# A change to a kernel

A Trainium2 kernel in Tile. Each change is traced through the code before it is run; then its result is given, and at the end why.

## The inputs

From the reference program:

~~~python
D_MODEL = 1024
BATCH = 1
SEQ = 512
DEPTH = 1
A_HEADS = 8
A_HEAD_DIM = 64
IDX_HEADS = 8
IDX_DIM = 64
TOPK_MAX = 256
Q_BLOCK = 128
ROPE_THETA = 10000.0
B_HEADS = 4
B_KEY_DIM = 128
B_VAL_DIM = 128
CONV_WIDTH = 4
CHUNK = 64
D_FF = 2816
MACARON_WEIGHT = 0.5
DEEPNORM_ALPHA = (2.0 * DEPTH) ** 0.25
DEEPNORM_BETA = (8.0 * DEPTH) ** -0.25
LN_EPS = 1e-5
RMS_EPS = 1e-6
N_MOD = 9
MIX_WIDTH = A_HEADS * A_HEAD_DIM + B_HEADS * B_VAL_DIM
IN_SPLITS = (A_HEADS * A_HEAD_DIM, A_HEAD_DIM, A_HEAD_DIM,
             IDX_HEADS * IDX_DIM, IDX_DIM, IDX_HEADS,
             B_HEADS * B_KEY_DIM, B_HEADS * B_KEY_DIM, B_HEADS * B_VAL_DIM,
             B_HEADS * B_VAL_DIM, B_HEADS, B_HEADS)
IN_WIDTH = sum(IN_SPLITS)
CONV_CH = 2 * B_HEADS * B_KEY_DIM + B_HEADS * B_VAL_DIM
kernel_name = "hymba_dsa_gdn_macaron_deepnorm_adaln"
~~~

The reference program's inputs, by name, type and shape:

~~~text
x: float32 [1, 512, 1024]
c: float32 [1, 1024]
positions: int32 [1, 512]
w_ada: float32 [1, 1024, 9216]
b_ada: float32 [1, 9216]
ffn1_w1: float32 [1, 1024, 2816]
ffn1_w3: float32 [1, 1024, 2816]
ffn1_w2: float32 [1, 2816, 1024]
ln1_g: float32 [1, 1024]
ln1_b: float32 [1, 1024]
w_in: float32 [1, 1024, 3280]
conv_w: float32 [1, 4, 1536]
a_log: float32 [1, 4]
dt_bias: float32 [1, 4]
dn_norm_g: float32 [1, 128]
w_out: float32 [1, 1024, 1024]
ln2_g: float32 [1, 1024]
ln2_b: float32 [1, 1024]
ffn2_w1: float32 [1, 1024, 2816]
ffn2_w3: float32 [1, 1024, 2816]
ffn2_w2: float32 [1, 2816, 1024]
ln3_g: float32 [1, 1024]
ln3_b: float32 [1, 1024]
~~~

## The kernel

This version passes the check below. Parts that the changes do not touch are left out, as marked.

~~~python
import heapq
import math
from contextlib import ExitStack
import numpy as np
import concourse.bass as bass
import concourse.tile as tile
from concourse import mybir
from concourse._compat import with_exitstack
F32 = mybir.dt.float32
F32R = mybir.dt.float32r
I32 = mybir.dt.int32
AF = mybir.ActivationFunctionType
ALU = mybir.AluOpType
P = 128
T = 512
D = 1024
KD = D // P
DFF = 2816
NF = DFF // P
G0 = 3
NBIG, NW, NRAW = 70, 4, 5
ALPHA = 2.0 ** 0.25
LN_EPS = 1e-5
RMS_EPS = 1e-6
NEG = -1.0e30
GONE = -3.0e38
PI = 3.1415925
SH1, SC1, G1, SH2, SC2, G2, SH3, SC3, G3 = range(9)
ADA_ORDER = (G1, SH2, SC2, G2, SH3, SC3, G3)
PAR = {}
# ... lines 31 to 35 left out
NPAR = _n
CST = {}
# ... lines 38 to 41 left out
NCST = _n
# ... lines 43 to 45 left out
    def put(name, a):
        c[:, CST[name][0]:CST[name][1]] = a
# ... lines 48 to 57 left out
def cols(v):
    return np.asarray(v).reshape(-1, P).T
# ... lines 60 to 72 left out
    def put(name, a):
        par[:, PAR[name][0]:PAR[name][1]] = a
# ... lines 75 to 109 left out
class Tile_:
    def __init__(s, pool, shape, dtype, tag, name, limit):
        s.pool, s.shape, s.dtype, s.tag, s.name, s.limit = pool, tuple(shape), dtype, tag, name, limit
        s.real = None
        s.width = int(np.prod(shape[1:]))
        s.log = []
        s.ops = []
    def get(s):
        if s.real is None:
            s.real = s.pool.tile(list(s.shape), s.dtype, tag=s.tag, name=s.name)
        return s.real
    def view(s):
        dims, st = [], 1
        for n in reversed(s.shape):
            dims.append((st, n))
            st *= n
        return View(s, (), 0, dims[::-1], s.dtype)
class View:
    def __init__(s, tile_, chain, off, dims, dtype):
        s.tile, s.chain, s.off, s.dims, s.dtype = tile_, chain, off, dims, dtype
    shape = property(lambda s: tuple(n for _, n in s.dims))
    def _new(s, step, off=None, dims=None, dtype=None):
        return View(s.tile, s.chain + (step,), s.off if off is None else off,
                    s.dims if dims is None else dims, dtype or s.dtype)
# ... lines 134 to 146 left out
    def bitcast(s, dtype):
        return s._new(("bitcast", dtype), dtype=dtype)
    def unsqueeze(s, ax):
        return s._new(("unsqueeze", ax), dims=s.dims[:ax] + [(0, 1)] + s.dims[ax:])
    def broadcast_to(s, shape):
        dims = [(st if n == m else 0, m) for (st, n), m in zip(s.dims, shape)]
        return s._new(("broadcast_to", list(shape)), dims=dims)
    def rearrange(s, pattern, **kw):
        left, right = pattern.split("->")
        def parse(x):
            res, group = [], None
            for w in x.replace("(", " ( ").replace(")", " ) ").split():
                if w == "(":
                    group = []
                elif w == ")":
                    res.append(group)
                    group = None
                elif group is not None:
                    group.append(w)
                else:
                    res.append([w])
            return res
        names = {}
        for grp, (st, n) in zip(parse(left), s.dims):
            known = 1
            for w in grp:
                known *= kw.get(w, 1)
            sizes = [kw.get(w, n // known) if len(grp) > 1 else n for w in grp]
            for w, m in zip(reversed(grp), reversed(sizes)):
                names[w] = (st, m)
                st *= m
        dims = []
        for grp in parse(right):
            st, n = names[grp[-1]]
            for w in reversed(grp[:-1]):
                n *= names[w][1]
            dims.append((st, n))
        return s._new(("rearrange", pattern, kw), dims=dims)
    def box(s):
        w = s.tile.width
        p0, c0 = divmod(s.off, w)
        p1, c1 = p0, c0
# ... lines 189 to 197 left out
    def free(s):
        n = 1
        for _, m in s.dims[1:]:
            n *= m
        return n
    def real(s):
        a = s.tile.get()
        for step in s.chain:
            if step[0] == "get":
                a = a[step[1]]
            elif step[0] == "rearrange":
                a = a.rearrange(step[1], **step[2])
            else:
                a = getattr(a, step[0])(step[1])
        return a
# ... lines 213 to 216 left out
    def __init__(s, g, name):
        s.g, s.name = g, name
    def __getattr__(s, meth):
        return lambda *a, **k: s.g.add(s.name, meth, a, k)
SILU_SET, EXP_SET = 1, 2
class Graph:
    def __init__(s, tc):
        s.tc, s.nc = tc, tc.nc
        s.ops = []
        for n in ("vector", "scalar", "gpsimd", "tensor", "sync"):
            setattr(s, n, Engine(s, n))
        s.boost = 0
        s.pe, s.ahead = [], 130
        s.limits = {}
    def tile(s, pool, shape, dtype, tag, name, limit=None):
        t = Tile_(pool, shape, dtype, tag, name, limit)
        if limit:
            s.limits[tag] = limit
        return t.view()
    def ext(s, ap):
        t = Tile_(None, ap.shape, ap.dtype, None, "ext", None)
        t.real = ap
        return t.view()
    def add(s, eng, meth, a, k):
        o = Op()
        o.i, o.eng, o.meth, o.args, o.kw = len(s.ops), eng, meth, a, k
        vs = [x for x in a if isinstance(x, View)]
        outs = vs[:1]
        ins = vs[1:]
        if meth == "tensor_tensor_reduce":
            outs.append(ins.pop())
        for key, x in k.items():
            if isinstance(x, View):
                (outs if key == "accum_out" else ins).append(x)
        o.outs, o.ins = outs, ins
        deps = set()
        for v, wr in [(x, False) for x in ins] + [(x, True) for x in outs]:
            t = v.tile
            if t.pool is None:
                continue
            b = v.box()
            if t.tag == "p":
                b = (0, P - 1, 0, t.width - 1)
            keep = []
            for (oo, ob, ow) in t.log:
                over = ob[0] <= b[1] and b[0] <= ob[1] and ob[2] <= b[3] and b[2] <= ob[3]
                if over and (wr or ow) and oo is not o:
                    deps.add(oo)
                    if wr and b[0] <= ob[0] and ob[1] <= b[1] and b[2] <= ob[2] and ob[3] <= b[3]:
                        continue
                keep.append((oo, ob, ow))
            keep.append((o, b, wr))
            t.log = keep
            t.ops.append(o)
        deps.discard(o)
        if not deps and any(v.tile.tag == "t" for v in outs) and len(s.pe) > s.ahead:
            deps.add(s.pe[-s.ahead])
        if eng == "tensor":
            s.pe.append(o)
        o.deps = deps
        o.tiles = {v.tile for v in ins + outs if v.tile.pool is not None}
        s.price(o)
        o.prio = o.i - s.boost
        o.users = []
        s.ops.append(o)
        return o
    def price(s, o):
# ... lines 284 to 318 left out
        else:
# ... lines 320 to 325 left out
            o.cost = max(c, 0.07)
    def order(s):
        for o in s.ops:
            o.ndep, o.ready = len(o.deps), 0.0
# ... lines 330 to 349 left out
        done = [False] * len(s.ops)
# ... lines 351 to 433 left out
        s.makespan = max(o.end for o in s.ops)
        return res
    def emit(s, seq):
        real = lambda x: x.real() if isinstance(x, View) else x
        with s.tc.manual_schedule():
            for o in seq:
                getattr(getattr(s.nc, o.eng), o.meth)(*[real(x) for x in o.args],
                                                      **{k: real(v) for k, v in o.kw.items()})
class Build:
    def __init__(s, ctx, tc, d, out, dbg=None):
        s.g = s.nc = Graph(tc)
        s.d = {k: s.g.ext(v) for k, v in d.items()}
        s.out = s.g.ext(out)
        s.dbg = {k: s.g.ext(v) for k, v in (dbg or {}).items()}
        pool = lambda n, b, **k: ctx.enter_context(tc.tile_pool(name=n, bufs=b, **k))
        s.const = pool("const", 1)
        s.big = pool("big", NBIG)
        s.wr = pool("wr", NW)
        s.wraw = pool("wraw", NRAW)
        s.dram = pool("dram", 1, space=bass.MemoryType.DRAM)
        s.small = pool("small", 10)
        s.acc = pool("acc", 3)
        s.ps = pool("ps", 8, space=bass.MemoryType.PSUM)
        s.uid = 0
    def name(s, n):
        s.uid += 1
        return f"{n}_{s.uid}"
    def t(s, n="t", dt=F32):
        return s.g.tile(s.big, [P, T], dt, "t", s.name(n), NBIG)
    def bank(s, n="p"):
        return s.g.tile(s.ps, [P, T], F32, "p", s.name(n), 8)
    def sm(s, w, n="sm", tag=None, dt=F32):
        big = w > 64
        return s.g.tile(s.acc if big else s.small, [P, w], dt, tag or f"s{w}", s.name(n), 3 if big else 10)
    def keep(s, w, n, dt=F32):
        return s.g.tile(s.const, [P, w], dt, n, n)
    def c_(s, name):
        a, b = CST[name]
        return s.cst[:, a:b]
    def p_(s, name, i=None):
        a, b = PAR[name]
        return s.par[:, a:b] if i is None else s.par[:, a + i:a + i + 1]
    def split(s, src, n="x"):
        nc = s.nc
        hi, lo = s.t(n + "h", F32R), s.t(n + "l", F32R)
        nc.scalar.activation(hi, src, AF.Copy)
        nc.vector.tensor_sub(lo, src, hi.bitcast(F32))
        return hi, lo
    def wload(s, src, n):
        nc = s.nc
        raw = s.g.tile(s.wraw, [P, 1024], F32, "raw", s.name("raw"), NRAW)
        nc.sync.dma_start(raw[:, :n], src)
        return raw
    def weights(s, src, n):
        nc = s.nc
        raw = s.wload(src, n)
        hi = s.g.tile(s.wr, [P, 1024], F32R, "hi", s.name("hi"), NW)
        nc.scalar.activation(hi[:, :n], raw[:, :n], AF.Copy)
        lo = s.g.tile(s.wr, [P, 1024], F32R, "lo", s.name("lo"), NW)
        nc.vector.tensor_sub(lo[:, :n], raw[:, :n], hi[:, :n].bitcast(F32))
        return hi, lo
    def mm3(s, out, wh, wl, xh, xl, start, stop):
        mm = s.nc.tensor.matmul
        mm(out, wh, xh, start=start, stop=False)
        mm(out, wh, xl, start=False, stop=False)
        mm(out, wl, xh, start=False, stop=stop)
    def setup(s):
        nc = s.nc
        s.par = s.keep(NPAR, "par")
        s.cst = s.keep(NCST, "cst")
        nc.gpsimd.dma_start(s.par, s.d["par"])
        nc.gpsimd.dma_start(s.cst, s.d["cst"])
        s.sc = s.keep(8, "silu_c")
        nc.scalar.activation(s.sc, s.p_("c"), AF.Silu)
        s.mod = {}
    def ada(s, ch):
        nc = s.nc
        acc = s.sm(256, "acc")
        av = acc.rearrange("p (g c) -> p g c", g=2)
        for q in range(2):
            raw = s.wload(s.d["wada"][2 * ch + q], 1024).rearrange("p (g k c) -> p g k c", g=2, k=4)
            for k in range(4):
                col = s.sc[:, 4 * q + k:4 * q + k + 1]
                if q == k == 0:
                    nc.vector.tensor_scalar(av, raw[:, :, 0, :], col, None, op0=ALU.mult)
                else:
                    nc.vector.scalar_tensor_tensor(av, raw[:, :, k, :], col, av, op0=ALU.mult, op1=ALU.add)
        pp = s.bank("ada")
        for g in range(2):
            nc.tensor.matmul(pp[:, g:g + 1], acc[:, g * P:(g + 1) * P], s.c_("ones")[:, 0:1], start=True, stop=True)
        if ch < 8:
            m = s.keep(2, f"mod1_{ch}")
            nc.vector.tensor_add(m, pp[:, 0:2], s.p_("bada")[:, 2 * ch:2 * ch + 2])
            s.mod[SH1, ch], s.mod[SC1, ch] = m[:, 0:1], m[:, 1:2]
            nc.vector.tensor_scalar(m[:, 1:2], m[:, 1:2], 1.0, None, op0=ALU.add)
        else:
            v, q = ADA_ORDER[(ch - 8) // 4], (ch - 8) % 4
            if q == 0:
                s.mod[v] = s.keep(8, f"mod_{v}")
            nc.vector.tensor_add(s.mod[v][:, 2 * q:2 * q + 2], pp[:, 0:2], s.p_("bada")[:, 2 * ch:2 * ch + 2])
    def ada_some(s, n):
        for _ in range(n):
            if s.ada_next < 36:
                s.ada(s.ada_next)
                s.ada_next += 1
    def glu(s, p1, p3):
        nc = s.nc
        a = s.t("sil")
        nc.scalar.activation(a, p1, AF.Silu)
        nc.vector.tensor_mul(a, a, p3)
        return s.split(a, "h")
    def first_group(s, src, us, halves):
        banks = [s.bank("g") for _ in range(6)]
        skew = 3 if len(halves) > 1 else 0
        ws = {}
        def go(k, c0, c1):
            uh, ul = us(k)
            for b in range(6):
                wh, wl = ws[k](b)
                s.mm3(banks[b][:, c0:c1], wh, wl, uh[:, c0:c1], ul[:, c0:c1],
                      k == 0 and c0 == 0, k == KD - 1 and c1 == T)
        for k in range(KD + skew):
            if k < KD:
                us(k)
                if skew and k < 2:
                    ws[k] = s.weights_big(src[k])
                else:
                    ws[k] = s.weights_of(src[k])
                go(k, *halves[0])
            if skew and k >= skew:
                go(k - skew, *halves[1])
                del ws[k - skew]
        return banks
    def weights_of(s, src):
        wh, wl = s.weights(src, 768)
        return lambda b: (wh[:, b * P:(b + 1) * P], wl[:, b * P:(b + 1) * P])
    def weights_big(s, src):
        nc = s.nc
        ts = []
        for o, n in ((0, 512), (512, 256)):
            raw = s.t("wb")
            nc.sync.dma_start(raw[:, :n], src[:, o:o + n])
            hi, lo = s.t("wbh", F32R), s.t("wbl", F32R)
            nc.scalar.activation(hi[:, :n], raw[:, :n], AF.Copy)
            nc.vector.tensor_sub(lo[:, :n], raw[:, :n], hi[:, :n].bitcast(F32))
            ts.append((hi, lo))
        def get(b):
            hi, lo = ts[b // 4]
            o = (b % 4) * P
            return hi[:, o:o + P], lo[:, o:o + P]
        return get
    def ffn(s, n, us, halves, ada_plan, res):
        nc = s.nc
        hs = []
        banks = s.first_group(s.d[f"f{n}a"], us, halves)
        banks = [banks[2 * g:2 * g + 2] for g in range(G0)]
        for p1, p3 in banks:
            hs.append(s.glu(p1, p3))
        for f in range(NF - G0):
            p1, p3 = s.bank("p1"), s.bank("p3")
            for b, pb in enumerate((p1, p3)):
                wh, wl = s.weights(s.d[f"f{n}b"][2 * f + b], 1024)
                for k in range(KD):
                    uh, ul = us(k)
                    o = k * P
                    s.mm3(pb, wh[:, o:o + P], wl[:, o:o + P], uh, ul, k == 0, k == KD - 1)
            hs.append(s.glu(p1, p3))
            s.ada_some(ada_plan(f))
        for dt in range(KD):
            src = s.d[f"f{n}c"][dt]
            ws = [s.weights(src[:, q * 1024:min(q * 1024 + 1024, NF * P)], min(1024, NF * P - q * 1024)) for q in range(3)]
            for c0, c1 in halves_of(dt):
                y = s.bank("y")
                for f in range(NF):
                    wh, wl = ws[f // 8]
                    o = (f % 8) * P
                    s.mm3(y[:, c0:c1], wh[:, o:o + P], wl[:, o:o + P], hs[f][0][:, c0:c1], hs[f][1][:, c0:c1],
                          f == 0, f == NF - 1)
                res(dt, y, c0, c1)
            s.ada_some(ada_plan(100 + dt))
    def rsqrt(s, v, w, n=3):
        nc = s.nc
        y, t, nv = s.sm(w, "rs"), s.sm(w, "rs"), s.sm(w, "rs")
        yi = y.bitcast(I32)
        nc.vector.tensor_scalar(yi, v.bitcast(I32), 1, None, op0=ALU.logical_shift_right)
        nc.vector.tensor_scalar(yi, yi, -1, 0x5F3759DF, op0=ALU.mult, op1=ALU.add)
        nc.vector.tensor_scalar(nv, v, -0.5, None, op0=ALU.mult)
        for _ in range(n):
            nc.vector.tensor_mul(t, y, y)
            nc.vector.tensor_mul(t, t, nv)
            nc.vector.scalar_tensor_tensor(y, t, 1.5, y, op0=ALU.add, op1=ALU.mult)
        return y
    def ln_begin(s):
        s.s1, s.s2 = s.t("s1"), s.t("s2")
        s.rs = {}
    def ln_add(s, dt, r, c0, c1):
        nc = s.nc
        s.rs[dt] = r
        if dt == 0:
            nc.gpsimd.tensor_copy(s.s1, r)
            nc.scalar.activation(s.s2, r, AF.Square)
            return
        last = dt == KD - 1
        sq = s.t("sq")
        nc.scalar.activation(sq[:, c0:c1], r[:, c0:c1], AF.Square)
        e = nc.vector if last else nc.gpsimd
        e.tensor_add(s.s1[:, c0:c1], s.s1[:, c0:c1], r[:, c0:c1])
        e.tensor_add(s.s2[:, c0:c1], s.s2[:, c0:c1], sq[:, c0:c1])
    def ln_stats(s, c0, c1):
        nc = s.nc
        n = (c1 - c0) // P
        st = s.bank("st")
        for i in range(n):
            for j, src in enumerate((s.s1, s.s2)):
                nc.tensor.matmul(st[:, j * n + i:j * n + i + 1], src[:, c0 + i * P:c0 + (i + 1) * P],
                                 s.c_("ones")[:, 0:1], start=True, stop=True)
        m = s.sm(2 * n, "m")
        nc.vector.tensor_scalar(m, st[:, 0:2 * n], 1.0 / D, None, op0=ALU.mult)
        v = s.sm(n, "v")
        nc.vector.tensor_mul(v, m[:, 0:n], m[:, 0:n])
        nc.vector.tensor_sub(v, m[:, n:2 * n], v)
        nc.vector.tensor_scalar(v, v, 0.0, LN_EPS, op0=ALU.max, op1=ALU.add)
        y = s.rsqrt(v, n)
        rows = s.bank("rows")
        for j, src in enumerate((m, y)):
            for i in range(n):
                nc.tensor.matmul(rows[:, (j * n + i) * P:(j * n + i + 1) * P],
                                 src[:, i:i + 1].broadcast_to([P, P]), s.c_("ident"), start=True, stop=True)
        return rows[:, 0:n * P], rows[:, n * P:2 * n * P]
def halves_of(dt):
    return ((0, 256), (256, 512)) if dt == KD - 1 else ((0, 512),)
ALL = ((0, 512),)
HALF = ((0, 256), (256, 512))
def body(s):
    nc = s.nc
    s.setup()
    s.ada_next = 8
    xs, u1 = [], [None] * KD
    def us1(k):
        if u1[k] is None:
            xs.append(s.t("x"))
            nc.gpsimd.dma_start(xs[k], s.d["xT"][k])
            s.ada(k)
            u = s.t("u")
            nc.vector.tensor_scalar(u, xs[k], s.mod[SC1, k], s.mod[SH1, k], op0=ALU.mult, op1=ALU.add)
            u1[k] = s.split(u, "u")
        return u1[k]
    s.ln_begin()
    g1h = s.keep(8, "g1h")
    def res1(dt, y, c0, c1):
        if c0 == 0:
            if dt == 0:
                nc.vector.tensor_scalar(g1h, s.mod[G1], 0.5, None, op0=ALU.mult)
            if dt == 3:
                angles(s)
            nc.gpsimd.tensor_scalar(xs[dt], xs[dt], ALPHA, None, op0=ALU.mult)
        r = xs[dt]
        nc.vector.scalar_tensor_tensor(r[:, c0:c1], y[:, c0:c1], g1h[:, dt:dt + 1], xs[dt][:, c0:c1],
                                       op0=ALU.mult, op1=ALU.add)
        s.ln_add(dt, r, c0, c1)
    s.ffn(1, us1, ALL, lambda f: 1 if f < 100 else 2, res1)
    def ln_apply(g, b, sc, sh, need_u=True):
        A, B, C, E = (s.keep(8, f"ln_{n}_{s.uid}") for n in "ABCE")
        if need_u:
            nc.vector.scalar_tensor_tensor(A, sc, 1.0, g, op0=ALU.add, op1=ALU.mult)
            nc.vector.scalar_tensor_tensor(B, sc, 1.0, b, op0=ALU.add, op1=ALU.mult)
            nc.vector.tensor_add(B, B, sh)
            nc.vector.tensor_scalar(C, g, ALPHA, None, op0=ALU.mult)
            nc.vector.tensor_scalar(E, b, ALPHA, None, op0=ALU.mult)
        rs = s.rs
        us = [(s.t("uh", F32R), s.t("ul", F32R)) for _ in range(KD)] if need_u else None
        for c0, c1 in HALF:
            mean, rstd = s.ln_stats(c0, c1)
            for k in range(KD):
                z = rs[k][:, c0:c1]
                nc.vector.tensor_sub(z, z, mean)
                nc.vector.tensor_mul(z, z, rstd)
                if need_u:
                    u = s.t("u")[:, c0:c1]
                    nc.vector.tensor_scalar(u, z, A[:, k:k + 1], B[:, k:k + 1], op0=ALU.mult, op1=ALU.add)
                    nc.scalar.activation(us[k][0][:, c0:c1], u, AF.Copy)
                    nc.vector.tensor_sub(us[k][1][:, c0:c1], u, us[k][0][:, c0:c1].bitcast(F32))
                    nc.gpsimd.tensor_scalar(z, z, C[:, k:k + 1], E[:, k:k + 1], op0=ALU.mult, op1=ALU.add)
                else:
                    nc.vector.tensor_scalar(z, z, g[:, k:k + 1], b[:, k:k + 1], op0=ALU.mult, op1=ALU.add)
                    nc.gpsimd.dma_start(s.out[k][:, c0:c1], z)
        return us
    u2 = ln_apply(s.p_("ln1g"), s.p_("ln1b"), s.mod[SC2], s.mod[SH2])
    if "x1" in s.dbg:
        for k in range(KD):
            nc.gpsimd.dma_start(s.dbg["x1"][k], s.rs[k])
    xs = [s.rs[k] for k in range(KD)]
    att, dno = mixer(s, u2)
    u2 = None
    s.ln_begin()
    def res2(dt, y, c0, c1):
        r = xs[dt]
        nc.vector.scalar_tensor_tensor(r[:, c0:c1], y[:, c0:c1], s.mod[G2][:, dt:dt + 1], r[:, c0:c1],
                                       op0=ALU.mult, op1=ALU.add)
        s.ln_add(dt, r, c0, c1)
    ks = att + dno
    for dt in range(KD):
        wh, wl = s.weights(s.d["wout"][dt], 1024)
        for c0, c1 in halves_of(dt):
            y = s.bank("y")
            for k in range(KD):
                s.mm3(y[:, c0:c1], wh[:, k * P:(k + 1) * P], wl[:, k * P:(k + 1) * P],
                      ks[k][0][:, c0:c1], ks[k][1][:, c0:c1], k == 0, k == KD - 1)
            res2(dt, y, c0, c1)
    att = dno = ks = None
    u3 = ln_apply(s.p_("ln2g"), s.p_("ln2b"), s.mod[SC3], s.mod[SH3])
    if "x2" in s.dbg:
        for k in range(KD):
            nc.gpsimd.dma_start(s.dbg["x2"][k], s.rs[k])
    xs3 = [s.rs[k] for k in range(KD)]
    s.ln_begin()
    g3h = s.keep(8, "g3h")
    def res3(dt, y, c0, c1):
        if dt == 0:
            nc.vector.tensor_scalar(g3h, s.mod[G3], 0.5, None, op0=ALU.mult)
        r = xs3[dt]
        nc.vector.scalar_tensor_tensor(r[:, c0:c1], y[:, c0:c1], g3h[:, dt:dt + 1], r[:, c0:c1],
                                       op0=ALU.mult, op1=ALU.add)
        s.ln_add(dt, r, c0, c1)
    s.ffn(2, lambda k: u3[k], HALF, lambda f: 0, res3)
    ln_apply(s.p_("ln3g"), s.p_("ln3b"), None, None, need_u=False)
def angles(s):
    nc = s.nc
    pi32 = s.t("pos", I32)
    nc.gpsimd.dma_start(pi32, s.d["pos"].broadcast_to([P, T]))
    ang = s.t("ang")
    nc.vector.tensor_copy(ang, pi32)
    nc.vector.tensor_scalar(ang, ang, s.c_("freq"), None, op0=ALU.mult)
    res = []
    C1 = 6.28125
    C2 = float(np.float32(np.float64(2 * np.pi - C1)).view(np.uint32) & 0xFFFFF000)
    C2 = float(np.array([int(C2)], np.uint32).view(np.float32)[0])
    C3 = float(np.float32(2 * np.pi - C1 - C2))
    MAGIC = 12582912.0
    for name, quarter in (("cos", 0.25), ("sin", 0.0)):
        n = s.t("n")
        nc.vector.tensor_scalar(n, ang, 1.0 / (2 * math.pi), quarter, op0=ALU.mult, op1=ALU.add)
        nc.vector.tensor_scalar(n, n, MAGIC, MAGIC, op0=ALU.add, op1=ALU.subtract)
        r = s.t(name)
        nc.vector.scalar_tensor_tensor(r, n, -C1, ang, op0=ALU.mult, op1=ALU.add)
        nc.vector.scalar_tensor_tensor(r, n, -C2, r, op0=ALU.mult, op1=ALU.add)
        nc.vector.scalar_tensor_tensor(r, n, -C3, r, op0=ALU.mult, op1=ALU.add)
        if quarter:
            nc.vector.tensor_scalar(r, r, math.pi / 2, PI, op0=ALU.add, op1=ALU.min)
            nc.vector.tensor_scalar(r, r, -PI, None, op0=ALU.max)
        else:
            nc.vector.tensor_scalar(r, r, -PI, PI, op0=ALU.max, op1=ALU.min)
        nc.scalar.activation(r, r, AF.Sin)
        res.append(r)
    s.cos, s.sin = res
def rope(s, a, b, n=P):
    nc = s.nc
    c, si = s.cos[:n], s.sin[:n]
    t1, t2, t3, t4 = (s.t("rp") for _ in range(4))
    nc.vector.tensor_mul(t1[:n], a[:n], c)
    nc.vector.tensor_mul(t2[:n], b[:n], si)
    nc.vector.tensor_sub(t1[:n], t1[:n], t2[:n])
    nc.gpsimd.tensor_mul(t3[:n], b[:n], c)
    nc.gpsimd.tensor_mul(t4[:n], a[:n], si)
    nc.gpsimd.tensor_add(t3[:n], t3[:n], t4[:n])
    return t1, t3
def twice(s, dr):
    nc = s.nc
    x = s.t("st")
    for r in range(2):
        nc.gpsimd.dma_start(x[r * 64:r * 64 + 64], dr.rearrange("b p t -> (b p) t"))
    return x
def q_stacks(s, a, b, name):
    nc = s.nc
    sa, sb = s.t("ca"), s.t("cb")
    nc.scalar.activation(sa, a, AF.Copy)
    nc.scalar.activation(sb, b, AF.Copy)
    dr = s.g.tile(s.dram, [4, 2, 32, T], F32, name, name)
    for half, x in enumerate(rope(s, sa, sb)):
        nc.gpsimd.dma_start(dr[:, half], x)
    res = []
    for h in range(4):
        x, st = twice(s, dr[h]), s.t("qs", F32R)
        nc.scalar.activation(st, x, AF.Copy)
        nc.vector.tensor_sub(st[64:], x[64:], st[64:].bitcast(F32))
        res.append(st)
    return res
def k_stacks(s, a, b):
    nc = s.nc
    dr = s.g.tile(s.dram, [2, 2, 32, T], F32, "kst", "kst")
    for half, x in enumerate(rope(s, a, b, 64)):
        nc.gpsimd.dma_start(dr[:, half], x[:64])
    return [s.split(twice(s, dr[w]), "ks") for w in range(2)]
def project(s, us, i, n=2):
    res = []
    for b in range(n):
        wh, wl = s.weights(s.d["winb"][i + b], 1024)
        pb = s.bank("pj")
        for k in range(KD):
            uh, ul = us[k]
            s.mm3(pb, wh[:, k * P:(k + 1) * P], wl[:, k * P:(k + 1) * P], uh, ul, k == 0, k == KD - 1)
        res.append(pb)
    return res
def conv_silu(s, pb, tile_i):
    nc = s.nc
    y = s.t("cv")
    w = lambda j: s.cvw[:, 4 * tile_i + j:4 * tile_i + j + 1]
    nc.scalar.activation(y, pb, AF.Identity, scale=w(3))
    for j in (2, 1, 0):
        sh = 3 - j
        nc.vector.scalar_tensor_tensor(y[:, sh:], pb[:, :T - sh], w(j), y[:, sh:], op0=ALU.mult, op1=ALU.add)
    th = s.t("th")
    nc.scalar.activation(th, y, AF.Tanh)
    nc.vector.scalar_tensor_tensor(y, th, 1.0, y, op0=ALU.add, op1=ALU.mult)
    return y
def gates(s, tok):
    nc = s.nc
    v4 = lambda x: x.rearrange("p (c h) -> p c h", c=4)
    gt = s.t("gt")
    used = iter(range(32))
    def n():
        i = next(used)
        return gt[:, 16 * i:16 * i + 16]
    bc = lambda x: x.unsqueeze(1).broadcast_to([P, 4, 4])
    xb, e, t, z, z2, p = n(), n(), n(), n(), n(), n()
    nc.vector.tensor_add(v4(xb), tok[:, :, 72:76], bc(s.p_("dtb")))
    nc.vector.tensor_scalar(t, xb, -1.0, None, op0=ALU.mult)
    nc.vector.tensor_max(t, t, xb)
    nc.scalar.activation(e, t, AF.Exp, scale=-1.0)
    nc.vector.tensor_scalar(t, e, 2.0, None, op0=ALU.add)
    nc.vector.reciprocal(t, t)
# ... lines 865 to 871 left out
    nc.vector.scalar_tensor_tensor(p, xb, 0.0, p, op0=ALU.max, op1=ALU.add)
    ea = s.sm(4, "ea")
    nc.scalar.activation(ea, s.p_("alog"), AF.Exp)
    la = s.keep(16, "la")
    nc.vector.scalar_tensor_tensor(v4(la), v4(p), -1.0, bc(ea), op0=ALU.mult, op1=ALU.mult)
    bb, b2, num = n(), n(), n()
    nc.vector.tensor_copy(v4(bb), tok[:, :, 76:80])
    nc.vector.tensor_scalar(b2, bb, -1.0, None, op0=ALU.mult)
    nc.vector.tensor_max(b2, b2, bb)
    nc.scalar.activation(b2, b2, AF.Exp, scale=-1.0)
# ... lines 882 to 885 left out
    nc.vector.tensor_mul(beta, num, b2)
    return la, beta
def index_scores(s, qi, ki, wi, qt):
    nc = s.nc
    w = (qt + 1) * P
    acc = s.t("sc")
    for h in range(8):
        pb = s.bank("ix")
        q = qi[h][:, qt * P:w]
        nc.tensor.matmul(pb[:, :w], q, ki[0][:, :w], start=True, stop=False)
        nc.tensor.matmul(pb[:, :w], q, ki[1][:, :w], start=False, stop=True)
        r = s.t("rl")
        nc.scalar.activation(r[:, :w], pb[:, :w], AF.Relu)
# ... lines 899 to 901 left out
        else:
            nc.vector.scalar_tensor_tensor(acc[:, :w], r[:, :w], col, acc[:, :w], op0=ALU.mult, op1=ALU.add)
    nc.vector.tensor_add(acc[:, w - P:w], acc[:, w - P:w], s.c_("cneg"))
    return acc
def index_bias(s, accs):
    nc = s.nc
    for _ in range(16):
        for acc, w in accs:
            m8 = s.sm(8, "m8")
            nc.vector.max(m8, acc[:, :w])
            nc.vector.match_replace(acc[:, :w], m8, acc[:, :w], GONE)
    for acc, w in accs:
        nc.vector.tensor_scalar(acc[:, :w], acc[:, :w], -2.0e38, NEG, op0=ALU.is_gt, op1=ALU.mult)
def attend(s, q, k, vh, vl, bias, qt, att):
    nc = s.nc
    w = (qt + 1) * P
    for g in range(2):
        ps = []
        for h in range(4 * g, 4 * g + 4):
            pb = s.bank("lg")
            qq = q[h][:, qt * P:w]
            nc.tensor.matmul(pb[:, :w], qq, k[0][:, :w], start=True, stop=False)
            nc.tensor.matmul(pb[:, :w], qq, k[1][:, :w], start=False, stop=True)
            x = s.t("x")
            mx, nm, sm = s.sm(1, "mx"), s.sm(1, "nm"), s.sm(1, "sum")
            nc.vector.tensor_tensor_reduce(x[:, :w], pb[:, :w], bias[:, :w], 1.0, GONE, ALU.add, ALU.max, mx)
            nc.vector.tensor_scalar(nm, mx, -0.125, None, op0=ALU.mult)
            nc.scalar.activation(x[:, :w], x[:, :w], AF.Exp, bias=nm, scale=0.125, accum_out=sm)
            nc.vector.reciprocal(sm, sm)
            nc.vector.tensor_scalar(x[:, :w], x[:, :w], sm, None, op0=ALU.mult)
            ps.append(x)
        o = s.bank("pv")
        for sb in range(qt + 1):
            tp = s.bank("pt")
            for i in range(4):
                nc.tensor.transpose(tp[:, i * P:(i + 1) * P], ps[i][:, sb * P:(sb + 1) * P], s.c_("ident"))
            th, tl = s.split(tp, "pt")
            s.mm3(o, vh[:, sb * P:(sb + 1) * P], vl[:, sb * P:(sb + 1) * P], th, tl, sb == 0, sb == qt)
        for i in range(4):
            h = 4 * g + i
            r0 = (h % 2) * 64
            hi, lo = att[h // 2]
            dst = slice(qt * P, w)
            src = o[r0:r0 + 64, i * P:(i + 1) * P]
            nc.scalar.activation(hi[r0:r0 + 64, dst], src, AF.Copy)
            nc.vector.tensor_sub(lo[r0:r0 + 64, dst], src, hi[r0:r0 + 64, dst].bitcast(F32))
def mixer(s, us):
    nc = s.nc
    banks = s.first_group(s.d["wina"], lambda k: us[k], HALF)
    k1, k2 = s.t("k1"), s.t("k2")
    nc.scalar.activation(k1, banks[0], AF.Copy)
    nc.scalar.activation(k2, banks[1], AF.Copy)
    ka, ki = k_stacks(s, k1, k2)
    qi = q_stacks(s, banks[2], banks[3], "qi0") + q_stacks(s, banks[4], banks[5], "qi1")
    tb = s.bank("tk")
    for c in range(4):
        nc.tensor.transpose(tb[:, c * P:(c + 1) * P], k2[:, c * P:(c + 1) * P], s.c_("ident"))
    tok = tb.rearrange("p (c f) -> p c f", c=4)
    wi = s.keep(32, "wi")
    nc.vector.tensor_scalar(wi.rearrange("p (c h) -> p c h", c=4), tok[:, :, 64:72], 8 ** -0.5 * 64 ** -0.5, None,
                            op0=ALU.mult)
    la, beta = gates(s, tok)
    tb = s.bank("tv")
    for c in range(4):
        nc.tensor.transpose(tb[:, c * P:(c + 1) * P], k1[:, c * P:(c + 1) * P], s.c_("ident"))
    va = tb.rearrange("p (c f) -> p c f", c=4)[:, :, 64:128]
    vh, vl = s.t("vh", F32R), s.t("vl", F32R)
    vh4, vl4 = (x.rearrange("p (c f) -> p c f", c=4) for x in (vh, vl))
    for r in range(2):
        nc.scalar.activation(vh4[:, :, r * 64:r * 64 + 64], va, AF.Copy)
        nc.vector.tensor_sub(vl4[:, :, r * 64:r * 64 + 64], va, vh4[:, :, r * 64:r * 64 + 64].bitcast(F32))
    s.cvw = s.keep(48, "cvw")
    nc.vector.tensor_scalar(s.cvw, s.p_("conv"), 0.5, None, op0=ALU.mult)
    cum = s.bank("cum")
    for j, m in enumerate(("triu", "sl", "ones")):
        nc.tensor.matmul(cum[:, 16 * j:16 * j + 16], s.c_(m), la, start=True, stop=True)
    dec = s.keep(48, "dec")
    nc.scalar.activation(dec, cum[:, :48], AF.Exp)
    gcol, kdec, glast = dec[:, 0:16], dec[:, 16:32], dec[:, 32:48]
    kT, vT, qT = [], [], []
    def heads(lst, base, ti):
        for g in range(2):
            for b, pb in enumerate(project(s, us, base + 2 * g)):
                lst.append(conv_silu(s, pb, ti + 2 * g + b))
    heads(kT, 0, 4)
# ... lines 987 to 990 left out
    for g in range(2):
        pa = project(s, us, 12 + 2 * g)
        qa += q_stacks(s, pa[0], pa[1], f"qa{g}")
    zs = []
# ... lines 995 to 1014 left out
    for h in range(4):
        sq = s.t("sq")
        nc.gpsimd.tensor_mul(sq, qT[h], qT[h])
        for c in range(4):
            nc.tensor.matmul(pq[:, c * 4 + h:c * 4 + h + 1], sq[:, c * P:(c + 1) * P], s.c_("ones")[:, 0:1],
                             start=True, stop=True)
    nc.vector.tensor_copy(ss[:, 16:32], pq[:, 0:16])
    nc.vector.tensor_scalar(ss, ss, RMS_EPS, None, op0=ALU.add)
    rn = s.rsqrt(ss, 32)
    nm = s.keep(96, "nm")
    rki, e1, ekd, ng, rq = (nm[:, 16 * j:16 * j + 16] for j in range(5))
    nc.vector.tensor_mul(rki, ss[:, 0:16], rn[:, 0:16])
    nc.vector.tensor_mul(e1, rn[:, 0:16], rn[:, 0:16])
    nc.vector.tensor_mul(e1, e1, beta)
    nc.vector.tensor_mul(ekd, e1, kdec)
    nc.vector.tensor_scalar(ng, gcol, -1.0, None, op0=ALU.mult)
    nc.vector.tensor_scalar(rq, rn[:, 16:32], 128 ** -0.5, None, op0=ALU.mult)
    bc4 = lambda x: x.unsqueeze(1).broadcast_to([P, 4, P])
    h4 = lambda x: x.rearrange("p (h i) -> p h i", h=4)
    kd, vr, aq, F = [], [], [], []
    dF = s.g.tile(s.dram, [4, P * T + 1024], F32, "dF", "dF")
    for c in range(4):
        for h in range(4):
            i = c * 4 + h
            nc.scalar.activation(kb[c][:, h * P:(h + 1) * P], kb[c][:, h * P:(h + 1) * P], AF.Identity,
                                 scale=ekd[:, i:i + 1])
        kd.append(kb[c])
        pb = s.bank("vt")
        v = s.t("vr")
        for h in range(4):
            nc.tensor.transpose(pb[:, h * P:(h + 1) * P], vT[h][:, c * P:(c + 1) * P], s.c_("ident"))
        for h in range(4):
            i = c * 4 + h
            nc.scalar.activation(v[:, h * P:(h + 1) * P], pb[:, h * P:(h + 1) * P], AF.Identity,
                                 scale=rki[:, i:i + 1])
        vr.append(v)
        lam = s.t("lam")
        eb = s.bank("eb")
        for h in range(4):
            i = c * 4 + h
            nc.gpsimd.tensor_scalar(lam[:, h * P:(h + 1) * P], s.c_("sl"), la[:, i:i + 1], None, op0=ALU.mult)
            nc.tensor.matmul(eb[:, h * P:(h + 1) * P], lam[:, h * P:(h + 1) * P], s.c_("triu"), start=True, stop=True)
        er = s.t("er")
        nc.scalar.activation(er, eb, AF.Exp)
        nc.gpsimd.tensor_mul(h4(er), h4(er), bc4(s.c_("triu")))
        for h in range(4):
            i = c * 4 + h
            nc.gpsimd.tensor_scalar(er[:, h * P:(h + 1) * P], er[:, h * P:(h + 1) * P], e1[:, i:i + 1], None,
                                    op0=ALU.mult)
        kk, kq = s.bank("kk"), s.bank("kq")
        for h in range(4):
            kc = kT[h][:, c * P:(c + 1) * P]
            nc.tensor.matmul(kk[:, h * P:(h + 1) * P], kc, kc, start=True, stop=True)
            nc.tensor.matmul(kq[:, h * P:(h + 1) * P], kc, qT[h][:, c * P:(c + 1) * P], start=True, stop=True)
        f, a = s.t("F"), s.t("aq")
        nc.vector.tensor_mul(f, kk, er)
        nc.vector.tensor_mul(a, kq, er)
        nc.sync.dma_start(dF[c, 0:P * T].rearrange("(p f) -> p f", p=P), f)
        F.append(f)
        aq.append(a)
    bl = s.t("bl")[:, 0:256]
    for c in range(4):
        for h in range(4):
            i = c * 4 + h
            nc.sync.dma_start(bl[i * 8:i * 8 + 8].rearrange("b (j i) -> b j i", j=16),
                              diag_src(dF, c, h))
    Y, YT, tmp = (s.t(t)[:, 0:256] for t in ("Y", "YT", "ytmp"))
    sq3 = lambda x: x.rearrange("p (a b) -> p a b", a=16)
    nc.gpsimd.memset(Y, 0.0)
    nc.gpsimd.memset(Y[:, 0:256:17], 1.0)
    b3, y3, t3 = sq3(bl), sq3(Y), sq3(tmp)
    for j in range(15):
# ... lines 1087 to 1091 left out
    X, XT = [], []
    for src, lst, nme in ((Y, X, "dX"), (YT, XT, "dXT")):
        dY = s.g.tile(s.dram, [16, 8, 16, 16], F32, nme, nme)
        nc.sync.dma_start(dY.rearrange("u b i j -> (u b) (i j)"), src)
        for c in range(4):
            x = s.t("X")
            nc.gpsimd.memset(x, 0.0)
            for b in range(8):
                nc.sync.dma_start(h4(x)[16 * b:16 * b + 16, :, 16 * b:16 * b + 16],
                                  dY[4 * c:4 * c + 4, b].rearrange("u i j -> i u j"))
            lst.append(x)
    for m in (32, 64, 128):
        for c in range(4):
            lm = s.t("lm")
            nc.gpsimd.tensor_mul(h4(lm), h4(F[c]), bc4(s.c_(f"m{m}")))
            p1 = s.bank("y1")
            sl = [slice(h * P, (h + 1) * P) for h in range(4)]
# ... lines 1109 to 1128 left out
    S = None
    sl = [slice(h * P, (h + 1) * P) for h in range(4)]
    for c in range(4):
        cs = slice(c * P, (c + 1) * P)
        R = vr[c]
# ... lines 1134 to 1165 left out
        if c:
            for h in range(4):
                i = c * 4 + h
                nc.vector.scalar_tensor_tensor(o[:, sl[h]], pqs[:, sl[h]], gcol[:, i:i + 1], o[:, sl[h]],
                                               op0=ALU.mult, op1=ALU.add)
        ms = s.sm(4, "ms")
        for h in range(4):
            junk = s.t("junk")
            nc.scalar.activation(junk[:, :P], o[:, sl[h]], AF.Square, accum_out=ms[:, h:h + 1])
        rq4 = rq[:, 4 * c:4 * c + 4]
        v = s.sm(4, "mv")
        nc.vector.tensor_mul(v, rq4, rq4)
        nc.vector.tensor_mul(v, v, ms)
# ... lines 1179 to 1181 left out
        for h in range(4):
            nc.vector.tensor_scalar(o[:, sl[h]], o[:, sl[h]], cf[:, h:h + 1], None, op0=ALU.mult)
        pt = s.bank("ot")
        for h in range(4):
            nc.tensor.transpose(pt[:, sl[h]], o[:, sl[h]], s.c_("ident"))
        of = s.t("of")
        for h in range(4):
            nc.vector.scalar_tensor_tensor(of[:, sl[h]], pt[:, sl[h]], dng, zs[h][:, cs], op0=ALU.mult, op1=ALU.mult)
            hi, lo = dno[h]
            nc.scalar.activation(hi[:, cs], of[:, sl[h]], AF.Copy)
            nc.vector.tensor_sub(lo[:, cs], of[:, sl[h]], hi[:, cs].bitcast(F32))
        if c < 3:
            S = Sn
    for name, lst in (("attn", att), ("dn", dno)):
        if name in s.dbg:
            for j, (hi, lo) in enumerate(lst):
                x = s.t("dbg")
                nc.vector.tensor_add(x, hi.bitcast(F32), lo.bitcast(F32))
                nc.gpsimd.dma_start(s.dbg[name][j], x)
    return att, dno
def diag_src(dF, c, h):
    step = 16 * T + 16
    a = dF[c, h * P:h * P + 8 * step].rearrange("(b r) -> b r", r=step)
    return a[:, 0:16 * T].rearrange("b (j q) -> b j q", q=T)[:, :, 0:16]
@with_exitstack
def tile_layer(ctx: ExitStack, tc, d, out, dbg=None):
    b = Build(ctx, tc, d, out, dbg)
    body(b)
    b.g.emit(b.g.order())
def kernel(**inputs):
    import concourse.bacc as bacc
    from concourse.bass_utils import run_bass_kernel_spmd
    nc = bacc.Bacc("TRN2", target_bir_lowering=False, num_devices=1)
    arrays, aps = {}, {}
    for name, a in lay(inputs).items():
        a = np.ascontiguousarray(a)
        key = f"in_{name}_dram"
        arrays[key] = a
        aps[name] = nc.dram_tensor(key, a.shape, mybir.dt.from_np(a.dtype), kind="ExternalInput").ap()
    out = nc.dram_tensor("out_0_dram", (KD, P, T), F32, kind="ExternalOutput").ap()
    with tile.TileContext(nc) as tc:
        tile_layer(tc, aps, out)
    r = run_bass_kernel_spmd(nc, [arrays], core_ids=[0])
    y = np.asarray(r.results[0]["out_0_dram"])
    return np.ascontiguousarray(y.reshape(D, T).T).reshape(1, T, D)
~~~

## The check

Each version is built for the chip and then run in the instruction-level simulator with its race detector on. The run must end, and the outputs must be finite and agree with the reference within bounds. A version can fail by a data race, a semaphore race, a deadlock, NaN or inf, wrong values, a read of memory that it has not written, or a refusal by the build. The simulator fills memory that was never written with NaN and refuses most reads of bytes that still belong to an earlier tile. Tile gives a tile its slot at its first write; tiles of one tag take their slots in the order in which the code first writes them, while other ready work may be reordered; a deadlock over slots is found when the kernel is built.

## Change 1, to the kernel above

~~~diff
--- before.py
+++ after.py
@@ -484,13 +484,13 @@
         raw = s.g.tile(s.wraw, [P, 1024], F32, "raw", s.name("raw"), NRAW)
         nc.sync.dma_start(raw[:, :n], src)
         return raw
-    def weights(s, src, n):
+    def weights(s, src, n, pool=False):
         nc = s.nc
         raw = s.wload(src, n)
         hi = s.g.tile(s.wr, [P, 1024], F32R, "hi", s.name("hi"), NW)
         nc.scalar.activation(hi[:, :n], raw[:, :n], AF.Copy)
         lo = s.g.tile(s.wr, [P, 1024], F32R, "lo", s.name("lo"), NW)
-        nc.vector.tensor_sub(lo[:, :n], raw[:, :n], hi[:, :n].bitcast(F32))
+        (nc.gpsimd if pool else nc.vector).tensor_sub(lo[:, :n], raw[:, :n], hi[:, :n].bitcast(F32))
         return hi, lo
     def mm3(s, out, wh, wl, xh, xl, start, stop):
         mm = s.nc.tensor.matmul
@@ -547,14 +547,13 @@
         skew = 3 if len(halves) > 1 else 0
         ws = {}
         def go(k, c0, c1):
-            uh, ul = us(k)
+            uh, ul = us(k, c0, c1)
             for b in range(6):
                 wh, wl = ws[k](b)
                 s.mm3(banks[b][:, c0:c1], wh, wl, uh[:, c0:c1], ul[:, c0:c1],
                       k == 0 and c0 == 0, k == KD - 1 and c1 == T)
         for k in range(KD + skew):
             if k < KD:
-                us(k)
                 if skew and k < 2:
                     ws[k] = s.weights_big(src[k])
                 else:
@@ -630,7 +629,7 @@
         nc = s.nc
         s.rs[dt] = r
         if dt == 0:
-            nc.gpsimd.tensor_copy(s.s1, r)
+            nc.gpsimd.tensor_scalar(s.s1, r, 1.0, 0.0, op0=ALU.mult, op1=ALU.add)
             nc.scalar.activation(s.s2, r, AF.Square)
             return
         last = dt == KD - 1
@@ -669,7 +668,7 @@
     s.setup()
     s.ada_next = 8
     xs, u1 = [], [None] * KD
-    def us1(k):
+    def us1(k, *_):
         if u1[k] is None:
             xs.append(s.t("x"))
             nc.gpsimd.dma_start(xs[k], s.d["xT"][k])
@@ -686,7 +685,7 @@
                 nc.vector.tensor_scalar(g1h, s.mod[G1], 0.5, None, op0=ALU.mult)
             if dt == 3:
                 angles(s)
-            nc.gpsimd.tensor_scalar(xs[dt], xs[dt], ALPHA, None, op0=ALU.mult)
+            nc.gpsimd.tensor_scalar(xs[dt], xs[dt], ALPHA, 1.0, op0=ALU.mult, op1=ALU.mult)
         r = xs[dt]
         nc.vector.scalar_tensor_tensor(r[:, c0:c1], y[:, c0:c1], g1h[:, dt:dt + 1], xs[dt][:, c0:c1],
                                        op0=ALU.mult, op1=ALU.add)
@@ -701,23 +700,31 @@
             nc.vector.tensor_scalar(C, g, ALPHA, None, op0=ALU.mult)
             nc.vector.tensor_scalar(E, b, ALPHA, None, op0=ALU.mult)
         rs = s.rs
-        us = [(s.t("uh", F32R), s.t("ul", F32R)) for _ in range(KD)] if need_u else None
-        for c0, c1 in HALF:
-            mean, rstd = s.ln_stats(c0, c1)
-            for k in range(KD):
-                z = rs[k][:, c0:c1]
-                nc.vector.tensor_sub(z, z, mean)
-                nc.vector.tensor_mul(z, z, rstd)
-                if need_u:
-                    u = s.t("u")[:, c0:c1]
-                    nc.vector.tensor_scalar(u, z, A[:, k:k + 1], B[:, k:k + 1], op0=ALU.mult, op1=ALU.add)
-                    nc.scalar.activation(us[k][0][:, c0:c1], u, AF.Copy)
-                    nc.vector.tensor_sub(us[k][1][:, c0:c1], u, us[k][0][:, c0:c1].bitcast(F32))
-                    nc.gpsimd.tensor_scalar(z, z, C[:, k:k + 1], E[:, k:k + 1], op0=ALU.mult, op1=ALU.add)
-                else:
-                    nc.vector.tensor_scalar(z, z, g[:, k:k + 1], b[:, k:k + 1], op0=ALU.mult, op1=ALU.add)
-                    nc.gpsimd.dma_start(s.out[k][:, c0:c1], z)
-        return us
+        us = [None] * KD
+        stats, done = {}, set()
+        def apply(k, c0=0, c1=T):
+            if (k, c0) in done or c1 - c0 == T:
+                return us[k]
+            done.add((k, c0))
+            if c0 not in stats:
+                stats[c0] = s.ln_stats(c0, c1)
+            mean, rstd = stats[c0]
+            z = rs[k][:, c0:c1]
+            nc.vector.tensor_sub(z, z, mean)
+            nc.vector.tensor_mul(z, z, rstd)
+            if need_u:
+                if us[k] is None:
+                    us[k] = (s.t("uh", F32R), s.t("ul", F32R))
+                u = s.t("u")[:, c0:c1]
+                nc.scalar.activation(u, z, AF.Identity, scale=A[:, k:k + 1], bias=B[:, k:k + 1])
+                nc.scalar.activation(us[k][0][:, c0:c1], u, AF.Copy)
+                nc.vector.tensor_sub(us[k][1][:, c0:c1], u, us[k][0][:, c0:c1].bitcast(F32))
+                nc.gpsimd.tensor_scalar(z, z, C[:, k:k + 1], E[:, k:k + 1], op0=ALU.mult, op1=ALU.add)
+            else:
+                nc.scalar.activation(z, z, AF.Identity, scale=g[:, k:k + 1], bias=b[:, k:k + 1])
+                nc.sync.dma_start(s.out[k][:, c0:c1], z)
+            return us[k]
+        return apply
     u2 = ln_apply(s.p_("ln1g"), s.p_("ln1b"), s.mod[SC2], s.mod[SH2])
     if "x1" in s.dbg:
         for k in range(KD):
@@ -755,8 +762,11 @@
         nc.vector.scalar_tensor_tensor(r[:, c0:c1], y[:, c0:c1], g3h[:, dt:dt + 1], r[:, c0:c1],
                                        op0=ALU.mult, op1=ALU.add)
         s.ln_add(dt, r, c0, c1)
-    s.ffn(2, lambda k: u3[k], HALF, lambda f: 0, res3)
-    ln_apply(s.p_("ln3g"), s.p_("ln3b"), None, None, need_u=False)
+    s.ffn(2, u3, HALF, lambda f: 0, res3)
+    fin = ln_apply(s.p_("ln3g"), s.p_("ln3b"), None, None, need_u=False)
+    for c0, c1 in HALF:
+        for k in range(KD):
+            fin(k, c0, c1)
 def angles(s):
     nc = s.nc
     pi32 = s.t("pos", I32)
@@ -801,7 +811,7 @@
     nc = s.nc
     x = s.t("st")
     for r in range(2):
-        nc.gpsimd.dma_start(x[r * 64:r * 64 + 64], dr.rearrange("b p t -> (b p) t"))
+        nc.sync.dma_start(x[r * 64:r * 64 + 64], dr.rearrange("b p t -> (b p) t"))
     return x
 def q_stacks(s, a, b, name):
     nc = s.nc
@@ -810,7 +820,7 @@
     nc.scalar.activation(sb, b, AF.Copy)
     dr = s.g.tile(s.dram, [4, 2, 32, T], F32, name, name)
     for half, x in enumerate(rope(s, sa, sb)):
-        nc.gpsimd.dma_start(dr[:, half], x)
+        nc.sync.dma_start(dr[:, half], x)
     res = []
     for h in range(4):
         x, st = twice(s, dr[h]), s.t("qs", F32R)
@@ -822,15 +832,15 @@
     nc = s.nc
     dr = s.g.tile(s.dram, [2, 2, 32, T], F32, "kst", "kst")
     for half, x in enumerate(rope(s, a, b, 64)):
-        nc.gpsimd.dma_start(dr[:, half], x[:64])
+        nc.sync.dma_start(dr[:, half], x[:64])
     return [s.split(twice(s, dr[w]), "ks") for w in range(2)]
 def project(s, us, i, n=2):
     res = []
     for b in range(n):
-        wh, wl = s.weights(s.d["winb"][i + b], 1024)
+        wh, wl = s.weights(s.d["winb"][i + b], 1024, pool=True)
         pb = s.bank("pj")
         for k in range(KD):
-            uh, ul = us[k]
+            uh, ul = us(k)
             s.mm3(pb, wh[:, k * P:(k + 1) * P], wl[:, k * P:(k + 1) * P], uh, ul, k == 0, k == KD - 1)
         res.append(pb)
     return res
@@ -928,7 +938,7 @@
             nc.vector.tensor_scalar(nm, mx, -0.125, None, op0=ALU.mult)
             nc.scalar.activation(x[:, :w], x[:, :w], AF.Exp, bias=nm, scale=0.125, accum_out=sm)
             nc.vector.reciprocal(sm, sm)
-            nc.vector.tensor_scalar(x[:, :w], x[:, :w], sm, None, op0=ALU.mult)
+            nc.scalar.activation(x[:, :w], x[:, :w], AF.Identity, scale=sm)
             ps.append(x)
         o = s.bank("pv")
         for sb in range(qt + 1):
@@ -947,7 +957,7 @@
             nc.vector.tensor_sub(lo[r0:r0 + 64, dst], src, hi[r0:r0 + 64, dst].bitcast(F32))
 def mixer(s, us):
     nc = s.nc
-    banks = s.first_group(s.d["wina"], lambda k: us[k], HALF)
+    banks = s.first_group(s.d["wina"], us, HALF)
     k1, k2 = s.t("k1"), s.t("k2")
     nc.scalar.activation(k1, banks[0], AF.Copy)
     nc.scalar.activation(k2, banks[1], AF.Copy)
@@ -1052,15 +1062,15 @@
         eb = s.bank("eb")
         for h in range(4):
             i = c * 4 + h
-            nc.gpsimd.tensor_scalar(lam[:, h * P:(h + 1) * P], s.c_("sl"), la[:, i:i + 1], None, op0=ALU.mult)
+            nc.gpsimd.tensor_scalar(lam[:, h * P:(h + 1) * P], s.c_("sl"), la[:, i:i + 1], 1.0, op0=ALU.mult, op1=ALU.mult)
             nc.tensor.matmul(eb[:, h * P:(h + 1) * P], lam[:, h * P:(h + 1) * P], s.c_("triu"), start=True, stop=True)
         er = s.t("er")
         nc.scalar.activation(er, eb, AF.Exp)
         nc.gpsimd.tensor_mul(h4(er), h4(er), bc4(s.c_("triu")))
         for h in range(4):
             i = c * 4 + h
-            nc.gpsimd.tensor_scalar(er[:, h * P:(h + 1) * P], er[:, h * P:(h + 1) * P], e1[:, i:i + 1], None,
-                                    op0=ALU.mult)
+            nc.gpsimd.tensor_scalar(er[:, h * P:(h + 1) * P], er[:, h * P:(h + 1) * P], e1[:, i:i + 1], 1.0,
+                                    op0=ALU.mult, op1=ALU.mult)
         kk, kq = s.bank("kk"), s.bank("kq")
         for h in range(4):
             kc = kT[h][:, c * P:(c + 1) * P]
@@ -1207,7 +1217,9 @@
 def tile_layer(ctx: ExitStack, tc, d, out, dbg=None):
     b = Build(ctx, tc, d, out, dbg)
     body(b)
-    b.g.emit(b.g.order())
+    seq = b.g.order()
+    tile_layer.makespan = b.g.makespan
+    b.g.emit(seq)
 def kernel(**inputs):
     import concourse.bacc as bacc
     from concourse.bass_utils import run_bass_kernel_spmd
~~~

### Trace

1. Hunks in order.
- `weights`: new `pool` flag; the `lo` subtraction (tag "lo", SBUF) may run on gpsimd.
- `first_group`: `us(k)` becomes `us(k, c0, c1)` inside `go`; the call before the weights goes.
- `ln_add`, dt 0: the gpsimd copy into `s.s1` becomes `tensor_scalar` times 1.0 plus 0.0.
- `us1` takes `*_`; `res1` scales with a second multiply by 1.0.
- `ln_apply`: the eager loop becomes a closure `apply(k, c0, c1)`; `ln_stats` (tag "p" banks, `s.s1`, `s.s2`) is called on demand; u and the final output move to scalar Identity; the output DMA moves to sync.
- Layer end: `u3` is passed as the closure; `fin` is called over HALF and k.
- `twice`, `q_stacks`, `k_stacks`: DMAs move to sync.
- `project`: `us(k)`, `pool=True`. `attend`: the scaling by `sm` moves to scalar. `mixer`: passes `us`.
- `lam`, `er`: second multiply by 1.0. `tile_layer`: stores the makespan.

2. Operand legality for the `lo` subtraction. `raw`, `hi` and `lo` come from `s.wraw` and `s.wr`, both SBUF pools. The Trainium skill says GpSimd cannot touch PSUM; no operand here is in PSUM. The dependency from the `hi` activation is recorded by `add`, since `hi` appears among the inputs through `bitcast`. Closed.

3. The other gpsimd edits. `s.s1`, `r`, `xs[dt]`, `lam` and `er` are tiles of `s.big`, with `s.c_("sl")` in the const pool; all are SBUF. The second operation is plus 0.0 or times 1.0, so values stand. In `attend`, `sm` is written by `accum_out` and inverted in place before the Identity reads it as `scale`; `add` scans keyword views, so the read is an input dependency. The moved DMAs still pass through `add` with the DRAM tile in the log, so the write `dr[:, half]` precedes the read in `twice` whatever queue issues it. These hold.

4. `first_group` with `us1`. At k = 0, weights come first, then `go(0, 0, 512)` calls `us1(0, 0, 512)`, which appends xs[0]; k = 3 appends xs[3]; k = 7 appends xs[7]. The append order still matches `xs[k]`. Later `us(k)` in `ffn` returns the stored pair. No name is missing.

5. Does `apply` return a pair for every call in the mixer? For k = 0, `go(0, 0, 256)` runs `apply(0, 0, 256)`: `us[0]` is created and its left half is written. At k = 3, `go(3, 0, 256)` is followed by `go(0, 256, 512)`, which fills the right half of `us[0]`. At loop k = 10, `go(7, 256, 512)` fills the last. `project` then calls `us(k)` with 0 and T, so `c1 - c0 == T` returns `us[k]`, complete by then. Within one k, the six-bank loop calls `us` once before it. Closed.

6. Are there enough banks? The first `apply` makes `st` and `rows`, then six "g" banks are written: 2 + 6 = 8. At k = 3 the second `ln_stats` makes another `st` and `rows`. The first `st` ends with the read `nc.vector.tensor_scalar(m, st[...])`, so the ninth tile can take its slot. The second `rows` is the tenth; the second `st` is released by its own copy to `m`, and the first `rows` lives until `apply(7, 0, 256)`. The live set is rows, six g, rows: 8. The closing reads are on vector and need none of the later banks, so no cycle is seen here.

7. Which `s.s1` and `s.s2` does the lazy call read for `u2`? `ln_stats` says `for j, src in enumerate((s.s1, s.s2))`, looked up when called. For the first norm, the order is `u2 = ln_apply(...)`, `att, dno = mixer(s, u2)`, `u2 = None`, `s.ln_begin()`. Both halves' statistics are taken inside `mixer`, in `first_group`, before `ln_begin` rebinds. The tiles are the ones filled by `res1`. The `rs` dict is captured as `rs = s.rs`. `xs` holds the same tiles and each is scaled by C and E before `res2`. Sound for this norm.

8. The same question for `u3`. The text after the second residual reads: `u3 = ln_apply(...)`, then `xs3 = [...]`, then `s.ln_begin()`, then `g3h`, then `s.ffn(2, u3, HALF, ...)`. `ln_apply` now only builds A, B, C and E and returns `apply`; no `ln_stats` has run. `s.ln_begin()` executes `s.s1, s.s2 = s.t("s1"), s.t("s2")`, two fresh tiles. `rs` was captured and survives; `s.s1` and `s.s2` were not captured.

9. Following the first trip: `ffn(2)` calls `first_group`; k = 0 calls `go(0, 0, 256)`, then `u3(0, 0, 256)`. `(0, 0)` is not in `done`, `0` is not in `stats`, so `s.ln_stats(0, 256)` runs. Its first matmul takes `src[:, 0:128]` as the stationary operand, with `src` the fresh `s.s1`. Who writes that tile before this? The only writers are in `ln_add`: at dt 0 `nc.gpsimd.tensor_scalar(s.s1, r, 1.0, 0.0, ...)` and `nc.scalar.activation(s.s2, r, AF.Square)`, and at each later dt the `e.tensor_add` into `s.s1` and the one into `s.s2`. `ln_add` is reached from `res3`, which `ffn` calls only in its last loop, after all of `first_group`.

10. Could the dependency graph put the writer first? In `add`, a read takes dependencies only on earlier logged accesses of its tile. The log of fresh `s.s1` is empty at that matmul, so no data dependency on a writer arises (at most the `ahead` pacing, which applies only to outputs of tag "t"). The later write finds the read in the log and is made to come after it. So every legal order reads first and writes later. At k = 3, `go(0, 256, 512)` repeats this for columns 256 to 511.

11. What do those bytes hold? The fresh tile belongs to tag "t" in `s.big`, 70 slots. Tile grants a slot at first write, and the first access here is a read, so the matmul reads storage that this tile has never written: bytes of an earlier tile or never-written NaN. The `s2` sums that `res2` accumulated are left unread. NaN or wrong statistics would only come downstream of that read.

12. Remaining places. `fin` is built after `ffn(2)`, with no `ln_begin` between, and its statistics read tiles that `res3` wrote by then. In it, `us[k]` stays None and the result is unused. `nc.scalar.activation(z, z, AF.Identity, scale=..., bias=...)` takes [P, 1] columns, which the Trainium skill describes as per-partition scale and bias operands. The output DMA reads `z` after that write by the log. The makespan is set at the end of `order()`. Parts of `order`, `price` and `__getitem__` are left out and nothing is guessed there.

13. Weighing: one fault, certain on every schedule: the second norm's statistics, delayed past `s.ln_begin()`, read replacement sum tiles that are not written until `res3`. The expected first report is a read of unwritten or another tile's memory. A refusal or deadlock at slot assignment is a smaller possibility, since the tile has a read before its first write; NaN is the consequence if the read were let through.

Verdict before the run: it reads memory that it has not written, or goes out of bounds (chance of passing: 3 in 100).

### Result

The version read memory that it had not written, or went out of bounds.

~~~text
RuntimeError: Attempt to read data for sbuf tensor s1_1382_158 (id: 38) accessed memory that's uninitialized
~~~

## Trying a fix

Steps 8 to 11 of the trace found this fault: tile `s1_1382_158` is likely the fresh `s.s1` whose storage `ln_stats` reads for `u3`. The repair must bind both sum tiles when `ln_apply` is called; moving `ln_begin` instead would only shift the dependence on call order.

~~~diff
--- before.py
+++ after.py
@@ -639,10 +639,10 @@
         e.tensor_add(s.s1[:, c0:c1], s.s1[:, c0:c1], r[:, c0:c1])
         e.tensor_add(s.s2[:, c0:c1], s.s2[:, c0:c1], sq[:, c0:c1])
-    def ln_stats(s, c0, c1):
+    def ln_stats(s, c0, c1, sums):
         nc = s.nc
         n = (c1 - c0) // P
         st = s.bank("st")
         for i in range(n):
-            for j, src in enumerate((s.s1, s.s2)):
+            for j, src in enumerate(sums):
                 nc.tensor.matmul(st[:, j * n + i:j * n + i + 1], src[:, c0 + i * P:c0 + (i + 1) * P],
                                  s.c_("ones")[:, 0:1], start=True, stop=True)
@@ -700,5 +700,5 @@
             nc.vector.tensor_scalar(C, g, ALPHA, None, op0=ALU.mult)
             nc.vector.tensor_scalar(E, b, ALPHA, None, op0=ALU.mult)
-        rs = s.rs
+        rs, sums = s.rs, (s.s1, s.s2)
         us = [None] * KD
         stats, done = {}, set()
@@ -708,5 +708,5 @@
             done.add((k, c0))
             if c0 not in stats:
-                stats[c0] = s.ln_stats(c0, c1)
+                stats[c0] = s.ln_stats(c0, c1, sums)
             mean, rstd = stats[c0]
             z = rs[k][:, c0:c1]
~~~

The closure for `u3` now reads the sums that `res2` filled, and those reads depend on its writes. The old pair of sum tiles lives until the second half's statistics at loop k = 3, which adds two tiles against 70 slots; the bank order is unchanged. The first and third norms read the same tiles as before. What remains is a hidden fault, such as a value bound crossed by the rounding of Identity near the top-k choice. Chance of passing: 88 in 100.

The patched version passed the check.

The run confirms that the captured pair closes the reported read, with the build, slots and values passing for the whole version; no hunk was run alone, and the patched version was not run on a chip. The patch cures the fault. It keeps the on-demand statistics and adds only the order that the data needs; its price is two sum tiles held longer. The other two norms use the same capture, so no other place needs mending. The word "must" in the try is too strong: by the code, calling `s.ln_begin()` only at the start of `res3` for dt 0 would also let the statistics read the filled pair, though it would keep them dependent on call order; that was not run.

## Why change 1 failed

The deciding rule, that a read needs written bytes, is in the check's text. `add` gives a read dependencies only on earlier logged accesses, so a later write is ordered behind it. Before the change the eager loop finished the statistics inside `ln_apply`, ahead of `s.ln_begin()`. On a chip (not run) the code alone shows harm: mean and variance would come from unrelated bytes.

The trace in hindsight. Step 8 decided it: `rs` was captured while `s.s1` and `s.s2` were looked up late; steps 9 and 10, which hold, showed that no order could put the writer first. Step 6's count holds too, and the patched version built and ran with it. Step 11 left open bytes of an earlier tile or never-written ones; the message reports uninitialized memory. Step 13's smaller possibility of a build refusal or deadlock is settled: the message comes from a read at run time.

To carry over. When eager work is turned into a closure that runs later, check each attribute it looks up at call time, such as `s.s1`, against every rebinding between the closure's creation and the last call that looks it up; here the second half's statistics look it up again at loop k = 3.
